# A change to a kernel

A Trainium2 kernel in raw Bass. Each change is traced through the code before it is run; then its result is given, and at the end why.

## The inputs

From the reference program:

~~~python
D_MODEL = 2048
BATCH = 1
SEQ = 256
DEPTH = 1
CHUNK = 64
D_MIX = D_MODEL
D_A = D_MIX // 2
D_B = D_MIX // 4
D_C = D_MIX - D_A - D_B
CONV_A = 3
GMLP_BLOCK = 128
HEADS_B = 4
HEAD_DIM_B = D_B // HEADS_B
CONV_C = 31
D_IN = 3 * D_A + 2 * D_B + 2 * D_C
N_EXPERTS = 32
N_GROUPS = 8
EXPERTS_PER_GROUP = N_EXPERTS // N_GROUPS
TOP_K = 2
D_EXPERT = D_MODEL // 4
MOE_BLOCK = 256
LN_EPS = 1e-5
DEEPNORM_ALPHA = (2 * DEPTH) ** 0.25
DEEPNORM_BETA = (8 * DEPTH) ** -0.25
kernel_name = "hybrid_conv_gmlp_conformer_grouped_moe_deepnorm"
_drawn_inputs = setup_inputs
def setup_inputs(seed: int = 0) -> dict:
    key = jax.random.key(seed)
    ks = jax.random.split(key, 24)
    L, D, E, F = DEPTH, D_MODEL, N_EXPERTS, D_EXPERT
    nrm = lambda k, shape, scale: jax.random.normal(k, shape, jnp.float32) * scale
    return {
        "x": nrm(ks[0], (BATCH, SEQ, D), 1.0),
        "ln_in_g": 1.0 + nrm(ks[1], (D,), 0.02),
        "ln_in_b": nrm(ks[2], (D,), 0.02),
        "w_in": nrm(ks[3], (L, D, D_IN), D ** -0.5),
        "conv_a": nrm(ks[4], (L, CONV_A, D_A), CONV_A ** -0.5),
        "gate_ws": nrm(ks[5], (L, HEADS_B, GMLP_BLOCK, GMLP_BLOCK), GMLP_BLOCK ** -0.5),
        "gate_bs": 1.0 + nrm(ks[6], (L, HEADS_B, GMLP_BLOCK), 0.1),
        "ln_v_g": 1.0 + nrm(ks[7], (L, D_B), 0.02),
        "ln_v_b": nrm(ks[8], (L, D_B), 0.02),
        "conv_c": nrm(ks[9], (L, CONV_C, D_C), CONV_C ** -0.5),
        "conv_c_b": nrm(ks[10], (L, D_C), 0.02),
        "ln_c_g": 1.0 + nrm(ks[11], (L, D_C), 0.02),
        "ln_c_b": nrm(ks[12], (L, D_C), 0.02),
        "w_out": nrm(ks[13], (L, D_MIX, D), DEEPNORM_BETA * D_MIX ** -0.5),
        "ln1_g": 1.0 + nrm(ks[14], (L, D), 0.02),
        "ln1_b": nrm(ks[15], (L, D), 0.02),
        "w_router": nrm(ks[16], (D, E), D ** -0.5),
        "b_router": nrm(ks[17], (E,), 0.01),
        "w1": nrm(ks[18], (L, E, D, F), D ** -0.5),
        "w3": nrm(ks[19], (L, E, D, F), D ** -0.5),
        "w2": nrm(ks[20], (L, E, F, D), DEEPNORM_BETA * F ** -0.5),
        "ln2_g": 1.0 + nrm(ks[21], (L, D), 0.02),
        "ln2_b": nrm(ks[22], (L, D), 0.02),
    }
def setup_inputs(seed=0):
    import zlib
    import numpy as np
    out = dict(_drawn_inputs(seed))
    spreads = {}
    factors = {'ln_v_g': 8.0,
     'ln_v_b': 14.447,
     'conv_c_b': 3.38,
     'ln_c_g': 13.762,
     'ln_c_b': 8.0,
     'ln2_g': 7.641,
     'ln2_b': 7.818}
    for name, (base, spread) in spreads.items():
        noise = np.random.default_rng([zlib.crc32(name.encode()), seed]).standard_normal(out[name].shape)
        drawn = base * np.exp(spread * noise) if base else spread * noise
        out[name] = __import__('jax').numpy.asarray(drawn.astype(out[name].dtype))
    for name, factor in factors.items():
        out[name] = (out[name] * factor).astype(out[name].dtype)
    return out
~~~

## The kernel

This version passes the check below. Parts that the changes do not touch are left out, as marked.

~~~python
from contextlib import ExitStack
import concourse.bass as bass
from concourse import mybir
P = 128
F32 = mybir.dt.float32
F32R = mybir.dt.float32r
I32 = mybir.dt.int32
ALU = mybir.AluOpType
ACT = mybir.ActivationFunctionType
AX_X = mybir.AxisListType.X
EPS = 1e-5
ALPHA = 2.0 ** 0.25
FAR = 1e30
def hybrid_layer(nc, x, ln_in_g, ln_in_b, w_in, conv_a, gate_ws, gate_bs, ln_v_g, ln_v_b,
                 conv_c, conv_c_b, ln_c_g, ln_c_b, w_out, ln1_g, ln1_b, w_router, b_router,
                 w1, w3, w2, ln2_g, ln2_b, out):
    _, SEQ, D = x.shape
    TT = SEQ // P
    KT = D // P
    TAPS_A, D_A = conv_a.shape[1:]
    TAPS_C, D_C = conv_c.shape[1:]
# ... lines 22 to 24 left out
    E = w_router.shape[1]
    FE = w1.shape[3]
    FT = FE // P
    CW = 512
    CT = CW // P
    NG, GE = 8, 4
    CAP = 64
    BLOCKS = SEQ // CAP
    PAIRS = E // 2
    NC = D // CW
    N_IN = w_in.shape[2] // CW
    N_OUT = NC
    N_MIX = N_IN + N_OUT
# ... lines 38 to 41 left out
    ROW_A = TAPS_C + 3
    ROWS = ROW_A + 2 * TAPS_A
# ... lines 44 to 47 left out
    UNITS = KT // UNIT
# ... lines 49 to 65 left out
    with ExitStack() as ctx:
        def sb(name, shape, dt=F32):
            return ctx.enter_context(nc.sbuf_tensor(name, shape, dt))
        def sem(name):
            return ctx.enter_context(nc.semaphore(name))
# ... lines 71 to 75 left out
        area_a = sb("area_a", [P, TT, D])
        area_b = sb("area_b", [P, TT, D])
        c_at = aligned()
        area_c = sb("area_c", [P, KT, SEQ])
        area_d = sb("area_d", [P, KT, SEQ])
        area_g = sb("area_g", [P, 2, D])
        psum = ctx.enter_context(nc.psum_tensor("psum", [P, 8, CW], F32))
# ... lines 83 to 101 left out
        u_cm = quarter(flat_g, 0).rearrange("p (c s) -> p c s", c=CT)
        v_tm = quarter(flat_g, 1).rearrange("p (t c) -> p t c", t=TT)
        yc = quarter(flat_g, 2).rearrange("p (c s) -> p c s", c=CT)
        gate_shift = quarter(flat_g, 3)[:, 0:HEADS * BLK].rearrange("p (h i) -> p h i", h=HEADS)
        at = 0
        smalls = []
        for parts, width in ((CT, PAD_C + SEQ), (CT, PAD_A + SEQ), (1, CW), (CT, ROWS), (HEADS, BLK), (HEADS, BLK),
                             (1, P)):
            smalls.append(slot0[:, at:at + parts * width].rearrange("p (c s) -> p c s", c=parts))
            at += parts * width
        assert at <= UNIT_FLOATS
# ... lines 113 to 119 stand in the diff
        before = sb("before", [P, P])
        slot_no = sb("slot_no", [P, 2 * TT, CAP])
        group_key = sb("group_key", [P, TT, NG])
        expert_key = sb("expert_key", [P, TT, E])
        b_rt = sb("b_rt", [P, E])
        stats = sb("stats", [P, TT, NC, 6])
        mv = sb("mv", [P, TT, 2])
        rstd = sb("rstd", [P, TT, 4])
        v_stats = sb("v_stats", [P, TT, 6])
        c_rstd = sb("c_rstd", [P, 2, SEQ])
        rank = sb("rank", [P, TT, (BLOCKS + 1) * E])
        gate = sb("gate", [P, TT, (BLOCKS + 1) * E])
        one_hot = sb("one_hot", [P, TT, 2, CAP])
        one_hot_g = sb("one_hot_g", [P, TT, 2, CAP])
        one_hot_gt = sb("one_hot_gt", [P, TT, P])
        overflow = sb("overflow", [P, 1], I32)
        flat_d = area_d[:].rearrange("p k s -> p (k s)")
        y_sb = flat_d[:, 0:2 * CW].rearrange("p (b d) -> p b d", b=2)
# ... lines 138 to 151 stand in the diff
        raw_loaded = [sem(f"raw_unit_loaded{i}") for i in range(UNITS)]
        s_ln, ln_turned, ln_chan_ready = sem("ln_rows_loaded_small"), sem("ln_rows_turned"), sem("ln_chan_ready")
        h_cm_ready = [sem(f"h_channel_major_ready{i}") for i in range(2)]
        first_low, in_low_pool = sem("first_low_half_ready"), sem("in_low_pool_ready")
        loaded = [sem(f"expert_unit_loaded{i}") for i in range(SLOTS)]
        high_ready, pool_low, dve_low = sem("high_ready"), sem("pool_low_ready"), sem("dve_low_ready")
        in_high, in_low = sem("in_high_ready"), sem("in_low_ready")
        consts = sem("consts_ready")
        units_done = sem("units_done")
        experts_done = sem("expert_units_done")
        drained = [sem(f"psum_drained{i}") for i in range(3)]
        extra_ready, extra_drained = sem("extra_ready"), sem("extra_drained")
        dve_step = sem("dve_step")
        var_ready, root_ready = sem("var_ready"), sem("root_ready")
        scale_ready, normed, stats_done = sem("norm_scale_ready"), sem("normed"), sem("stats_done")
        h0_ready, vn_ready, conv_c_step = sem("h0_ready"), sem("vn_ready"), sem("conv_c_step")
        z_ready, z_used, y_b_done = sem("z_ready"), sem("z_used"), sem("y_b_done")
# ... lines 169 to 175 stand in the diff
        onehot_ready, gated_ready = sem("onehot_ready"), sem("gated_onehot_ready")
        gather_ready, gather_drained = sem("gather_ready"), sem("gather_drained")
        silu_ready, hidden_ready = sem("silu_ready"), sem("hidden_ready")
        ht_ready, ht_drained = sem("hidden_t_ready"), sem("hidden_t_drained")
        gt_ready, gt_drained = sem("onehot_t_ready"), sem("onehot_t_drained")
        y_ready, y_drained = sem("y_ready"), sem("y_drained")
        comb_ready, comb_added = sem("combined_ready"), sem("combined_added")
        y_out = sem("y_out")
# ... lines 184 to 188 left out
        def spread(row):
            return row.partition_broadcast(P)
        block = ctx.enter_context(nc.Block())
        @block.sync
        def _(sp):
# ... lines 194 to 199 left out
            for u in range(N_UNITS):
                n, q = divmod(u, UNITS)
                if n < N_IN:
                    src = w_in[0][:, in_cols[n]:in_cols[n] + CW]
                else:
                    src = w_out[0][:, (n - N_IN) * CW:(n - N_IN + 1) * CW]
                if u >= UNITS:
                    if u == UNITS:
                        sp.wait_ge(first_low, 1)
                    if q < UNITS - 1:
                        sp.wait_ge(pool_low, pool_lows(u - UNITS + 1))
                    else:
                        sp.wait_ge(dve_low, n)
                sp.dma_start(raw_unit(u), src.rearrange("(q k p) c -> q p k c", q=UNITS, p=P)[q]).then_inc(
                    raw_loaded[q], 16)
                if u == UNITS - 1:
# ... lines 216 to 222 stand in the diff
                for i in range(2):
                    e = 2 * pair + i
                    if j < 8:
                        src = (w1, w3)[j // 4][0, e].rearrange("(q k p) f -> q p k f", q=4, p=P)[j % 4]
                    else:
                        src = w2[0, e].rearrange("(f p) (c d) -> c p f d", p=P, c=NC)[j - 8]
                    sp.dma_start(slot(m)[:, i], src).then_inc(loaded[m % SLOTS], 16)
            load_expert_unit(0, 0, 0)
            sp.wait_ge(pool_low, pool_lows(N_UNITS))
            sp.wait_ge(dve_low, N_MIX)
            load_expert_unit(1, 1, 0)
            load_expert_unit(2, 2, 0)
            sp.wait_ge(units_done, N_UNITS)
# ... lines 236 to 242 stand in the diff
            load_expert_unit(SLOTS - 1, SLOTS - 1, 0)
            with sp.Fori(0, PAIRS // TWO - 1) as i2:
                for n in range(SLOTS, SLOTS + TWO * STEP_UNITS):
                    sp.wait_ge(experts_done, TWO * STEP_UNITS * i2 + n - SLOTS + 1)
                    load_expert_unit(n, n % STEP_UNITS, TWO * i2 + n // STEP_UNITS)
            for m in range((PAIRS - TWO) * STEP_UNITS + SLOTS, PAIRS * STEP_UNITS):
                sp.wait_ge(experts_done, m - SLOTS + 1)
                load_expert_unit(m, m % STEP_UNITS, m // STEP_UNITS)
            sp.wait_ge(flag_ready, 1)
            more = sp.value_load(overflow[0:1, 0:1], min_val=0, max_val=1)
            with sp.If(more > 0):
                with sp.Fori(1, BLOCKS) as b:
# ... lines 255 to 261 left out
            for t in range(TT):
                for h in range(2):
                    sp.wait_ge(y_out, 2 * t + h + 1)
                    cols = slice(h * D // 2, (h + 1) * D // 2)
# ... lines 266 to 304 left out
        def _(pe):
            pe.wait_ge(consts, CONSTS)
            def turn_rows(ready, t):
                for g in range(KT // 4):
                    if g % 2 == 0:
                        pe.wait_ge(ready, 2 * t + g // 2 + 1)
                    for j in range(4):
                        k = 4 * g + j
                        mm = pe.transpose(psum[:, 4 * t + g, j * P:(j + 1) * P],
                                          area_b[:, t, k * P:(k + 1) * P], ident[:])
                    mm.then_inc(extra_ready, 1)
# ... lines 316 to 329 left out
            def channels(n):
# ... lines 331 to 333 left out
                for q in range(UNITS):
# ... lines 335 to 339 left out
                    for k in range(UNIT):
                        kk = UNIT * q + k
                        for c in range(CT):
                            for a, b in PRODUCTS:
                                mm = pe.matmul(o[:, c, :], w[a][:, k, c * P:(c + 1) * P], in_part[b][:, kk, :],
# ... lines 345 to 347 left out
            def tokens(n):
                if n >= 3:
                    pe.wait_ge(drained[n % 3], n // 3)
                o = chunk_psum(n)
                for q in range(UNITS):
                    w = unit(UNITS * n + q)
                    if n == N_IN:
                        pe.wait_ge(in_high, TT * KT // 4 + q + 1)
                        pe.wait_ge(in_low, GROUPS + q + 1)
                    for k in range(UNIT):
                        kk = UNIT * q + k
                        for t in range(TT):
                            for a, b in PRODUCTS:
                                mm = pe.matmul(o[:, t, :], in_part[a][:, kk, t * P:(t + 1) * P], w[b][:, k, :],
                                               start=kk == 0 and a + b == 0, stop=kk == KT - 1 and a == 1)
                    mm.then_inc(units_done, 1)
            channels(0)
            pe.wait_ge(s_small, 16 * 6)
# ... lines 366 to 372 stand in the diff
            mm.then_inc(extra_ready, 1)
            channels(1)
            tokens(2)
# ... lines 376 to 379 left out
            for h in range(HEADS):
                for t in range(TT):
                    mm = pe.matmul(z[:, h, t * P:(t + 1) * P], v_tm[:, t, h * P:(h + 1) * P], ws_t[:, h, :],
                                   start=True, stop=True)
            mm.then_inc(z_ready, 1)
            channels(5)
            pe.wait_ge(z_used, 1)
            pe.wait_ge(conv_c_step, TAPS_C * CT)
            for c in range(CT):
                mm = pe.matmul(psum[:, 6, 0:SEQ], mean_w[:], yc[:, c, :], start=c == 0, stop=c == CT - 1)
            mm.then_inc(c_mean, 1)
            channels(6)
            channels(7)
            pe.wait_ge(c_sq, 1)
            for c in range(CT):
                mm = pe.matmul(psum[:, 7, 0:SEQ], mean_w[:], sigm[:, c, :], start=c == 0, stop=c == CT - 1)
# ... lines 396 to 415 stand in the diff
            pe.matmul(psum[:, 1, E:2 * E], ones[:], picks[:, 0, :], start=True, stop=False)
            pe.matmul(psum[:, 1, E:2 * E], before[:], picks[:, 1, :], start=False, stop=True)
            pe.matmul(psum[:, 1, 2 * E:3 * E], ones[:], picks[:, 0, :], start=True, stop=False)
            pe.matmul(psum[:, 1, 2 * E:3 * E], ones[:], picks[:, 1, :], start=False, stop=True).then_inc(ranks_ready, 1)
            def gather(it):
                pe.wait_ge(onehot_ready, it + 1)
                for g in range(KT // 4):
                    if g >= 2:
                        pe.wait_ge(gather_drained, 4 * it + g - 1)
                    for j in range(4):
                        k = 4 * g + j
                        for t in range(TT):
                            mm = pe.matmul(psum[:, 2 + g % 2, j * P:(j + 1) * P],
# ... lines 429 to 432 left out
            def step(i2, s):
# ... lines 434 to 440 left out
                for j in range(2 * UNITS):
                    w = arrived(j)
                    for k in range(UNIT):
                        kk = UNIT * (j % UNITS) + k
                        for i in range(2):
                            mm = pe.matmul(psum[i * CAP:(i + 1) * CAP, j // UNITS, :],
# ... lines 447 to 452 left out
                for f in range(FT):
                    mm = pe.transpose(psum[:, 2, f * P:(f + 1) * P], hidden[:, f * P:(f + 1) * P], ident[:])
# ... lines 455 to 474 left out
                def combine(c):
# ... lines 476 to 480 left out
                    for t in range(TT):
                        mm = pe.matmul(psum[:, 6 + t, :], one_hot_gt[:, t, :], y_sb[:, c % 2, :],
# ... lines 483 to 508 left out
        def _(act):
            act.dma_start(rows[0:TAPS_C, :], conv_c[0]).then_inc(s_small, 16)
            for r, src in enumerate((conv_c_b, ln_c_g, ln_c_b)):
                act.dma_start(rows[TAPS_C + r:TAPS_C + r + 1, :], src).then_inc(s_small, 16)
            for h in range(2):
                act.dma_start(rows[ROW_A + h * TAPS_A:ROW_A + (h + 1) * TAPS_A, :],
# ... lines 515 to 520 stand in the diff
            def normalise(n):
                for t in range(TT):
                    normalise_tile(n, t)
            def normalise_tile(n, t):
                act.wait_ge(scale_ready, TT * n + t + 1)
                for h in range(2):
                    cols = slice(h * D // 2, (h + 1) * D // 2)
                    act.activation(area_b[:, t, cols], area_a[:, t, cols], ACT.Identity,
                                   scale=rstd[:, t, 2:3], bias=rstd[:, t, 3:4]).then_inc(normed, 1)
# ... lines 530 to 534 left out
            def input_plain(g):
                t, k = divmod(4 * g, KT)
                act.wait_ge(extra_ready, g + 1)
                for j in range(4):
                    ins = act.activation(area_d[:, k + j, t * P:(t + 1) * P], psum[:, g, j * P:(j + 1) * P],
                                         ACT.Identity, scale=ln_chan[:, 0, k + j:k + j + 1],
                                         bias=ln_chan[:, 1, k + j:k + j + 1])
                ins.then_inc(h_cm_ready[1], 1)
            def input_high(g):
                t, k = divmod(4 * g, KT)
                e, n = brought[g]
                act.wait_ge(h_cm_ready[e], n + 1)
                at = slice(k, k + 4), slice(t * P, (t + 1) * P)
                act.activation(in_part[0][:, at[0], at[1]], area_d[:, at[0], at[1]], ACT.Copy).then_inc(in_high, 1)
# ... lines 549 to 556 stand in the diff
            normalise_tile(0, 1)
            for g in in_order:
                if g == 5:
                    input_plain(5)
# ... lines 561 to 563 left out
            def load_rows():
                act.wait_ge(h0_ready, 2 * TT)
                act.dma_start(v_rows[:, 0, :], spread(ln_v_g[0])).then_inc(s_vrow, 16)
                act.dma_start(v_rows[:, 1, :], spread(ln_v_b[0])).then_inc(s_vrow, 16)
                act.dma_start(gate_shift, spread(gate_bs[0])).then_inc(s_vrow, 16)
            def keep_small():
# ... lines 570 to 575 stand in the diff
                act.activation(ws_t[P // 2:P, :, BLK // 2:], wsp[P // 2:P, :, BLK // 2:],
                               ACT.Copy).then_inc(extra_drained, 1)
            def after_chunk(n):
                act.wait_ge(units_done, UNITS * (n + 1))
                if n == 0:
                    act.activation(plain, channel_psum(n), ACT.Copy).then_inc(drained[0], 1)
                elif n == 1:
                    act.activation(sigm, channel_psum(n), ACT.Sigmoid).then_inc(drained[1], 1)
                elif n == 3:
                    act.activation(u_cm, channel_psum(n), ACT.Copy).then_inc(drained[0], 1)
# ... lines 586 to 591 left out
                elif n == 8:
                    act.wait_ge(c_norm, 1)
                    for c in range(CT):
                        act.activation(area_d[:, 12 + c, :], yc[:, c, :], ACT.Silu,
                                       scale=chan[:, c, TAPS_C + 1:TAPS_C + 2],
                                       bias=chan[:, c, TAPS_C + 2:TAPS_C + 3]).then_inc(yc_done, 1)
                elif n == N_IN - 1:
                    for q in range(UNITS):
                        if q == 1:
                            act.wait_ge(drained[0], 4)
                        elif q == 2:
                            act.wait_ge(y_b_done, 1)
# ... lines 604 to 641 stand in the diff
                keep_gathered(it + 1)
                act.wait_ge(ht_ready, it + 1)
                act.activation(hidden_t, psum[:, 2, :].rearrange("p (f s) -> p f s", f=FT),
                               ACT.Copy).then_inc(ht_drained, 1)
                act.wait_ge(gt_ready, it + 1)
                act.activation(one_hot_gt[:], psum[:, 3, 0:TT * P].rearrange("p (t s) -> p t s", t=TT),
                               ACT.Copy).then_inc(gt_drained, 1)
                for c in range(NC):
# ... lines 650 to 652 left out
                    act.activation(y_sb[:, c % 2, :], psum[:, 4 + c % 2, :],
                                   ACT.Copy).then_inc(y_drained, 1)
# ... lines 655 to 659 left out
            with act.If(more > 0):
                with act.Fori(PAIRS, BLOCKS * PAIRS) as it:
                    step(it)
# ... lines 663 to 670 stand in the diff
            v = nc.vector
            steps = [0]
            def link(ins):
                steps[0] += 1
                ins.then_inc(dve_step, 1)
                dve.wait_ge(dve_step, steps[0])
            def variance(t):
                v.tensor_scalar(rstd[:, t, 0], mv[:, t, 1], EPS, None, ALU.add).then_inc(var_ready, 1)
# ... lines 679 to 701 stand in the diff
            for t in range(TT):
                dve.wait_ge(s_x[t], 16)
# ... lines 704 to 713 stand in the diff
                dve.wait_ge(in_high, TT * (q + 1))
                v.tensor_tensor(in_part[1][:, tiles, P:SEQ], area_d[:, tiles, P:SEQ],
                                in_part[0][:, tiles, P:SEQ].bitcast(F32), ALU.subtract).then_inc(in_low, 1)
            def input_plain(g):
                t, k = divmod(4 * g, KT)
                dve.wait_ge(extra_ready, g + 1)
                for j in range(4):
                    ins = v.tensor_scalar(area_d[:, k + j, t * P:(t + 1) * P],
                                          psum[:, g, j * P:(j + 1) * P], ln_chan[:, 0, k + j:k + j + 1],
                                          ln_chan[:, 1, k + j:k + j + 1], ALU.mult, ALU.add)
                ins.then_inc(h_cm_ready[0], 1)
# ... lines 725 to 735 left out
            scale_shift(0, h0_ready)
# ... lines 737 to 739 left out
                high, rest = w_part[u % SPLITS]
                v.tensor_tensor(rest[:], raw_unit(u), high[:].bitcast(F32), ALU.subtract).then_inc(dve_low, 1)
            def glu_product():
# ... lines 743 to 749 stand in the diff
                    for c in range(CT):
                        if k >= 1:
                            dve.wait_ge(conv_c_step, (k - 1) * CT + c + 1)
                        tap = chan[:, c, k:k + 1]
                        src = glu[:, c, k:k + SEQ]
                        if k == 0:
                            ins = v.tensor_scalar(yc[:, c, :], src, tap, chan[:, c, TAPS_C:TAPS_C + 1],
                                                  ALU.mult, ALU.add)
                        else:
                            ins = v.scalar_tensor_tensor(out=yc[:, c, :], in0=src, scalar=tap, in1=yc[:, c, :],
                                                         op0=ALU.mult, op1=ALU.add)
                        ins.then_inc(conv_c_step, 1)
# ... lines 762 to 768 left out
            def v_normalise():
                inverse_root(3, slice(0, TT))
                link(v.tensor_scalar(v_tm[:, 0, :], v_ps[:, 0, :], mv[:, 0, 0:1], rstd[:, 0, 2:3],
                                     ALU.subtract, ALU.mult))
                v.tensor_scalar(v_tm[:, 1, :], v_ps[:, 1, :], mv[:, 1, 0:1], rstd[:, 1, 2:3],
                                ALU.subtract, ALU.mult).then_inc(drained[2], 1)
                dve.wait_ge(drained[2], 1)
                dve.wait_ge(s_vrow, 16 * 4)
                link(v.tensor_tensor(v_tm, v_tm, v_rows[:, 0:1, :].to_broadcast([P, TT, CW]), ALU.mult))
                v.tensor_tensor(v_tm, v_tm, v_rows[:, 1:2, :].to_broadcast([P, TT, CW]),
                                ALU.add).then_inc(vn_ready, 1)
            def gate_b():
# ... lines 781 to 785 left out
                dve.wait_ge(drained[0], 2)
                v.tensor_tensor(area_d[:, 8:12, :], work, u_cm, ALU.mult).then_inc(y_b_done, 1)
            def norm_c_difference():
                dve.wait_ge(c_mean, 1)
                mean = psum[:, 6:7, 0:SEQ].to_broadcast([P, CT, SEQ])
                link(v.tensor_tensor(yc, yc, mean, ALU.subtract))
                v.tensor_tensor(sigm, yc, yc, ALU.mult).then_inc(c_sq, 1)
            def norm_c():
                dve.wait_ge(c_var, 1)
                v.tensor_scalar(c_rstd[:, 0, :], psum[:, 7, 0:SEQ], EPS, None, ALU.add).then_inc(c_varused, 1)
# ... lines 796 to 801 stand in the diff
                dve.wait_ge(drained[1], 2 + a)
                v.tensor_tensor(gated_x[:, :, PAD_A:], plain, channel_psum(n + 1), ALU.mult).then_inc(drained[2], 1)
                dve.wait_ge(drained[2], 2 + a)
                dve.wait_ge(y_b_done, 1)
                first = CT * TAPS_A * a
                for k in range(TAPS_A):
                    for c in range(CT):
                        if k >= 1:
                            dve.wait_ge(conv_step, first + (k - 1) * CT + c + 1)
                        tap = chan[:, c, ROW_A + TAPS_A * a + k:ROW_A + TAPS_A * a + k + 1]
                        src = gated_x[:, c, k:k + SEQ]
                        if k == 0:
                            ins = v.tensor_scalar(work[:, c, :], src, tap, None, ALU.mult)
                        else:
                            ins = v.scalar_tensor_tensor(out=work[:, c, :], in0=src, scalar=tap, in1=work[:, c, :],
# ... lines 817 to 829 left out
            def residual(n):
                dve.wait_ge(units_done, UNITS * (n + 1))
                cols = slice((n - N_IN) * CW, (n - N_IN + 1) * CW)
                for t in range(TT):
                    ins = v.scalar_tensor_tensor(out=area_a[:, t, cols], in0=area_b[:, t, cols], scalar=ALPHA,
                                                 in1=chunk_psum(n)[:, t, :], op0=ALU.mult, op1=ALU.add)
                    if t < TT - 1:
                        link(ins)
                ins.then_inc(drained[n % 3], 1)
                dve.wait_ge(drained[n % 3], n // 3 + 1)
                for t in range(TT):
                    link(v.bn_stats(stats[:, t, n - N_IN, :], area_a[:, t, cols]))
            low(0)
            low(1)
            low(2)
            glu_product()
# ... lines 846 to 854 stand in the diff
            conv_c_taps(23, TAPS_C)
            low(6)
            norm_c_difference()
            conv_a_half(0)
            low(7)
# ... lines 860 to 865 stand in the diff
            low_output(0)
            gate_a(1)
            for q in range(1, UNITS):
                low_output(q)
            low(10)
            for n in range(N_IN, N_MIX):
                if n < N_MIX - 1:
                    low(n + 1)
# ... lines 874 to 888 stand in the diff
            q = tmp.rearrange("p (n g) -> p n g", n=4)
            r = small.rearrange("p (n g) -> p n g", n=4)
            link(v.tensor_tensor(q[:, 0, :], s4[:, :, 0], s4[:, :, 1], ALU.max))
# ... lines 892 to 898 left out
            link(v.tensor_tensor(q[:, 0, :], r[:, 0, :], r[:, 3, :], ALU.add))
# ... lines 900 to 947 left out
            def step(it):
# ... lines 949 to 956 left out
                v.tensor_tensor(hidden, silu_h, psum[:, 1, :], ALU.mult).then_inc(hidden_ready, 1)
                for c in range(NC):
                    dve.wait_ge(comb_ready, 4 * it + c + 1)
                    cols = slice(c * CW, (c + 1) * CW)
                    v.tensor_tensor(area_a[:, 0, cols], area_a[:, 0, cols], psum[:, 6, :], ALU.add)
                    v.tensor_tensor(area_a[:, 1, cols], area_a[:, 1, cols], psum[:, 7, :],
                                    ALU.add).then_inc(comb_added, 1)
# ... lines 964 to 970 stand in the diff
            more = dve.value_load(overflow[0:1, 0:1], min_val=0, max_val=1)
            with dve.If(more > 0):
                with dve.Fori(PAIRS, BLOCKS * PAIRS) as it:
                    step(it)
                dve.wait_ge(stats_done, NC * PAIRS * BLOCKS)
            with dve.Else():
# ... lines 977 to 985 stand in the diff
        "ln2_g", "ln2_b"]
def kernel(**inputs):
    import numpy as _np
# ... lines 989 to 1002 left out
~~~

## The check

Each version is built for the chip and then run in the instruction-level simulator with its race detector on. The run must end, and the outputs must be finite and agree with the reference within bounds. A version can fail by a data race, a semaphore race, a deadlock, NaN or inf, wrong values, a read of memory that it has not written, or a refusal by the build. The simulator fills memory that was never written with NaN and refuses most reads of bytes that still belong to an earlier tile.

## Change 1, to the kernel above

~~~diff
--- before.py
+++ after.py
@@ -113,7 +113,7 @@
         glu, gated_x, rows_all, chan, ws_raw, ws_t, ln_all = smalls
         ln_rows = ln_all[0:2 * KT, 0, :]
         rows = rows_all[0:ROWS, 0, :]
-        ln_chan = sb("ln_chan", [P, 2, KT])
+        ln_chan = sb("ln_chan", [P, 4, KT])
         ident = sb("ident", [P, P])
         ones = sb("ones", [P, P])
         mean_w = sb("mean_w", [P, P])
@@ -138,14 +138,19 @@
         silu_h, hidden, hidden_2, rt_2 = (flat_d[:, n * CW:(n + 1) * CW] for n in (2, 3, 4, 7))
         hidden_t = hidden_2.rearrange("p (f s) -> p f s", f=FT)
         rt = rt_2.rearrange("p (n w) -> p n w", w=TT * E)
-        w_rt = flat_d[:, 5 * CW:6 * CW].rearrange("p (k e) -> p k e", k=KT)
         ln2_scale = area_c[:].rearrange("p k s -> p (k s)")[:, D:2 * D]
         ln2_shift = [flat_d[:, 5 * CW:7 * CW], sb("ln2_shift1", [P, D // 2])[:]]
+        w_rt, w_scaled = (ln2_shift[1][:, n * KT * E:(n + 1) * KT * E].rearrange("p (k e) -> p k e", k=KT)
+                          for n in range(2))
+        w_sums, logit_rows = (one_hot_g[:, t].rearrange("p r e -> p (r e)")[:, 0:2 * E].rearrange(
+            "p (r e) -> p r e", r=2) for t in range(2))
+        logit_bias = one_hot[:].rearrange("p t i s -> p (t i s)")[:, 0:TT * E]
+        assert 2 * KT * E <= D // 2
         slots = [slot0[:]] + [ring[:, i, :] for i in range(SLOTS - 2)] + [flat_g]
         def slot(m):
             return slots[m % SLOTS].rearrange("p (i k f) -> p i k f", i=2, k=UNIT)
         gathered = area_c[:].rearrange("p k s -> p (k s)")[:, 0:KT * P].rearrange("p (k s) -> p k s", k=KT)
-        s_rt, s_g2 = sem("router_weights_loaded"), sem("ln2_shift_loaded")
+        s_rt, s_g2 = sem("router_weights_loaded"), sem("ln2_rows_loaded")
         s_x = [sem(f"x_loaded{t}") for t in range(TT)]
         s_small, s_ws, s_g, s_vrow, s_out = (
             sem(n) for n in ("rows_loaded", "ws_loaded", "ln_rows_loaded", "v_rows_loaded", "stored"))
@@ -169,7 +174,9 @@
         c_mean, c_sq, c_var, c_varused, c_norm, yc_done = (
             sem(n) for n in ("c_mean_ready", "c_squares_ready", "c_var_ready", "c_var_used", "c_normed", "y_c_done"))
         conv_step = sem("conv_a_step")
-        x1_ready, res_ready = sem("x1_ready"), sem("residual_ready")
+        x1_ready = sem("residual_ready")
+        w_sums_ready, rows_summed, rows_kept = sem("w_sums_ready"), sem("rows_summed"), sem("rows_kept")
+        r_turned, r_kept, logits_fixed = sem("sums_turned"), sem("sums_kept"), sem("logits_fixed")
         logits_ready, probs_ready, picks_ready, ranks_ready = (
             sem(n) for n in ("logits_ready", "probs_ready", "picks_ready", "ranks_ready"))
         flag_ready = sem("flag_ready")
@@ -216,7 +223,6 @@
                     sp.dma_start(area_g[:, 0, :], spread(ln_in_g)).then_inc(s_g, 16)
                     sp.dma_start(area_g[:, 1, :], spread(ln_in_b)).then_inc(s_g, 16)
             sp.wait_ge(units_done, UNITS * (N_IN + 1))
-            sp.dma_start(w_rt, w_router.rearrange("(k p) e -> p k e", p=P)).then_inc(s_rt, 16)
             sp.dma_start(area_g[:, 0, :], spread(ln1_g[0])).then_inc(s_g, 16)
             sp.dma_start(area_g[:, 1, :], spread(ln1_b[0])).then_inc(s_g, 16)
             def load_expert_unit(m, j, pair):
@@ -236,7 +242,7 @@
             for m in range(3, SLOTS - 1):
                 load_expert_unit(m, m, 0)
             sp.wait_ge(logits_ready, 1)
-            sp.dma_start(ln2_scale, spread(ln2_g[0])).then_inc(s_g, 16)
+            sp.dma_start(ln2_scale, spread(ln2_g[0])).then_inc(s_g2, 16)
             for h in range(2):
                 sp.dma_start(ln2_shift[h], spread(ln2_b[0][h * D // 2:(h + 1) * D // 2])).then_inc(s_g2, 16)
             sp.wait_ge(x1_ready, 2 * TT)
@@ -366,7 +372,9 @@
             for c in range(CT):
                 mm = pe.transpose(psum[:, 6, c * ROWS:(c + 1) * ROWS], rows[:, c * P:(c + 1) * P],
                                   ident[0:ROWS, 0:ROWS])
-            mm.then_inc(extra_ready, 1)
+            pe.wait_ge(s_ln, 16 * 4)
+            pe.transpose(psum[:, 6, CT * ROWS:CT * ROWS + 2 * KT], ln_rows,
+                         ident[0:2 * KT, 0:2 * KT]).then_inc(extra_ready, 1)
             pe.wait_ge(s_ws, 16)
             for h in range(HEADS):
                 mm = pe.transpose(psum[:, 7, h * P:(h + 1) * P], ws_raw[:, h, :], ident[:])
@@ -396,20 +404,45 @@
             mm.then_inc(c_var, 1)
             channels(8)
             channels(9)
-            for c in range(N_OUT):
-                tokens(N_IN + c)
-            for b in range(3):
-                pe.wait_ge(drained[b], -(-(N_MIX - b) // 3))
-            pe.wait_ge(c_varused, 1)
-            for t in range(TT):
-                turn_rows(x1_ready, t)
-            pe.wait_ge(extra_drained, 2 + TT * KT // 4)
-            pe.wait_ge(s_rt, 16)
-            for t in range(TT):
-                for k in range(KT):
-                    mm = pe.matmul(psum[:, 0, t * E:(t + 1) * E], area_c[:, k, t * P:(t + 1) * P],
-                                   w_rt[:, k, :], start=k == 0, stop=k == KT - 1)
-            mm.then_inc(logits_ready, 1)
+            pe.wait_ge(w_sums_ready, 1)
+            pe.matmul(psum[:, 6, 0:2 * E], ones[:], w_sums.rearrange("p r e -> p (r e)"),
+                      start=True, stop=True).then_inc(rows_summed, 1)
+            def turn_sums(c):
+                n = N_IN + c
+                pe.wait_ge(drained[n % 3], n // 3 + 1)
+                if c == 0:
+                    pe.wait_ge(rows_kept, 1)
+                    pe.wait_ge(c_varused, 1)
+                else:
+                    pe.wait_ge(r_kept, TT * c)
+                for t in range(TT):
+                    for j in range(CT):
+                        at = c * CW + j * P
+                        mm = pe.transpose(psum[:, 6 + t, j * P:(j + 1) * P], area_a[:, t, at:at + P], ident[:])
+                    mm.then_inc(r_turned, 1)
+            def logits(c):
+                if c == 0:
+                    pe.wait_ge(drained[2], 4)
+                pe.wait_ge(r_kept, TT * (c + 1))
+                for j in range(CT):
+                    k = CT * c + j
+                    for t in range(TT):
+                        mm = pe.matmul(psum[:, 4, t * E:(t + 1) * E], area_d[:, k, t * P:(t + 1) * P],
+                                       w_scaled[:, k, :], start=k == 0 and t == 0, stop=k == KT - 1,
+                                       skip_group_check=True)
+                return mm
+            tokens(N_IN)
+            tokens(N_IN + 1)
+            turn_sums(0)
+            tokens(N_IN + 2)
+            turn_sums(1)
+            logits(0)
+            tokens(N_IN + 3)
+            turn_sums(2)
+            logits(1)
+            logits(2)
+            turn_sums(3)
+            logits(3).then_inc(logits_ready, 1)
             pe.wait_ge(picks_ready, 1)
             picks = rt[:, 5, :].rearrange("p (t e) -> p t e", t=TT)
             pe.matmul(psum[:, 1, 0:E], before[:], picks[:, 0, :], start=True, stop=True)
@@ -515,6 +548,7 @@
                               conv_a[0][:, h * CW:(h + 1) * CW]).then_inc(s_small, 16)
             act.dma_start(ws_raw[:], gate_ws[0].rearrange("h i j -> i h j")).then_inc(s_ws, 16)
             act.dma_start(b_rt[:], spread(b_router)).then_inc(s_vrow, 16)
+            act.dma_start(w_rt, w_router.rearrange("(k p) e -> p k e", p=P)).then_inc(s_rt, 16)
             def root(n, t):
                 act.wait_ge(var_ready, n)
                 act.activation(rstd[:, t, 1], rstd[:, t, 0], ACT.Sqrt).then_inc(root_ready, 1)
@@ -549,8 +583,11 @@
             root(1, slice(0, 1))
             normalise_tile(0, 0)
             act.wait_ge(ln_turned, 1)
-            act.activation(ln_chan[:], psum[:, 7, 0:2 * KT].rearrange("p (r k) -> p r k", r=2),
+            act.activation(ln_chan[:, 0:2], psum[:, 7, 0:2 * KT].rearrange("p (r k) -> p r k", r=2),
                            ACT.Copy).then_inc(ln_chan_ready, 1)
+            for r, src in enumerate((ln1_g[0], ln1_b[0])):
+                act.dma_start(ln_rows[r * KT:(r + 1) * KT, :],
+                              src.rearrange("(k p) -> k p", p=P)).then_inc(s_ln, 16)
             act.wait_ge(ln_chan_ready, 1)
             input_plain(1)
             root(2, slice(1, 2))
@@ -570,6 +607,8 @@
                 act.wait_ge(extra_ready, TT * KT // 4 + 1)
                 act.activation(chan[:], psum[:, 6, 0:CT * ROWS].rearrange("p (c r) -> p c r", c=CT),
                                ACT.Copy).then_inc(extra_drained, 1)
+                act.activation(ln_chan[:, 2:4], psum[:, 6, CT * ROWS:CT * ROWS + 2 * KT].rearrange(
+                    "p (r k) -> p r k", r=2), ACT.Copy).then_inc(extra_drained, 1)
                 act.wait_ge(extra_ready, TT * KT // 4 + 2)
                 wsp = psum[:, 7, :].rearrange("p (h i) -> p h i", h=HEADS)
                 act.activation(ws_t[0:P // 2], wsp[0:P // 2], ACT.Copy)
@@ -604,38 +643,46 @@
                         rows_q = slice(4 * q, 4 * q + 4)
                         act.activation(in_part[0][:, rows_q, :], area_d[:, rows_q, :],
                                        ACT.Copy).then_inc(in_high, 1)
+            def keep_sums(c):
+                for t in range(TT):
+                    act.wait_ge(r_turned, TT * c + t + 1)
+                    act.activation(area_d[:, CT * c:CT * (c + 1), t * P:(t + 1) * P],
+                                   psum[:, 6 + t, :].rearrange("p (j s) -> p j s", j=CT),
+                                   ACT.Copy).then_inc(r_kept, 1)
             for u in range(1, N_UNITS):
                 high(u)
                 if u == UNITS - 1:
                     load_rows()
                 if u == UNITS + 2:
                     keep_small()
-                if u == 4 * UNITS + 1:
+                if u == 4 * UNITS - 1:
                     root(3, slice(0, TT))
                 if u == 9 * UNITS - 1:
                     act.wait_ge(c_varused, 1)
                     act.activation(c_rstd[:, 1, :], c_rstd[:, 0, :], ACT.Sqrt).then_inc(root_ready, 1)
+                if u == UNITS * N_IN + 2:
+                    act.wait_ge(rows_summed, 1)
+                    act.activation(logit_rows, psum[:, 6, 0:2 * E].rearrange("p (r e) -> p r e", r=2),
+                                   ACT.Copy).then_inc(rows_kept, 1)
+                for c in range(2):
+                    if u == UNITS * (N_IN + 2 + c) + 2:
+                        keep_sums(c)
                 n, q = divmod(u - 1, UNITS)
                 if q == 0 and 1 <= n <= N_IN:
                     after_chunk(n - 1)
-            for t in range(TT):
-                root(4 + t, slice(t, t + 1))
+            keep_sums(2)
+            keep_sums(3)
+            root(4, slice(0, TT))
+            act.wait_ge(logits_fixed, 1)
+            act.activation(rt[:, 0, :], rt[:, 7, :], ACT.Sigmoid).then_inc(probs_ready, 1)
             normalise(1)
-            for g in range(TT * KT // 4):
-                t, k = divmod(4 * g, KT)
-                act.wait_ge(extra_ready, 2 + TT * KT // 4 + g + 1)
-                act.activation(area_c[:, k:k + 4, t * P:(t + 1) * P],
-                               psum[:, g, :].rearrange("p (j s) -> p j s", j=4), ACT.Copy).then_inc(extra_drained, 1)
-            act.wait_ge(logits_ready, 1)
-            act.activation(rt[:, 0, :], psum[:, 0, 0:TT * E], ACT.Sigmoid).then_inc(probs_ready, 1)
-            for t in range(TT):
-                act.activation(area_a[:, t, :], area_b[:, t, :], ACT.Copy, scale=ALPHA).then_inc(res_ready, 1)
             def keep_gathered(it):
                 for g in range(KT // 4):
                     act.wait_ge(gather_ready, 4 * it + g + 1)
-                    act.activation(gathered[:, 4 * g:4 * g + 4, :],
-                                   psum[:, 2 + g % 2, :].rearrange("p (j s) -> p j s", j=4),
-                                   ACT.Copy).then_inc(gather_drained, 1)
+                    for k in range(4 * g, 4 * g + 4):
+                        ins = act.activation(gathered[:, k, :], psum[:, 2 + g % 2, k % 4 * P:(k % 4 + 1) * P],
+                                             ACT.Identity, scale=ln_chan[:, 2, k:k + 1], bias=ln_chan[:, 3, k:k + 1])
+                    ins.then_inc(gather_drained, 1)
             def step(it):
                 act.wait_ge(experts_done, STEP_UNITS * it + UNITS)
                 act.activation(silu_h, psum[:, 0, :], ACT.Silu).then_inc(silu_ready, 1)
@@ -663,8 +710,7 @@
                 act.nop()
             with act.Else():
                 act.nop()
-            for t in range(TT):
-                root(6 + t, slice(t, t + 1))
+            root(5, slice(0, TT))
             normalise(2)
         @block.vector
         def _(dve):
@@ -679,23 +725,21 @@
             def inverse_root(n, t):
                 dve.wait_ge(root_ready, n)
                 link(v.reciprocal(rstd[:, t, 2], rstd[:, t, 1]))
-            def norm_scale(n, t):
-                one = slice(t, t + 1)
+            def norm_scale(n, one):
                 inverse_root(n, one)
                 v.scalar_tensor_tensor(out=rstd[:, one, 3], in0=mv[:, one, 0], scalar=-1.0, in1=rstd[:, one, 2],
-                                       op0=ALU.mult, op1=ALU.mult).then_inc(scale_ready, 1)
+                                       op0=ALU.mult, op1=ALU.mult).then_inc(scale_ready, one.stop - one.start)
             def scale_shift(n, ready):
                 for t in range(TT):
                     for h in range(2):
                         cols = slice(h * D // 2, (h + 1) * D // 2)
                         dst = area_b[:, t, cols]
                         dve.wait_ge(normed, 2 * TT * n + 2 * t + h + 1)
-                        if n < 2:
-                            dve.wait_ge(s_g, 32 * (n + 1))
+                        if n == 0:
+                            dve.wait_ge(s_g, 32)
                             scale, shift = area_g[:, 0, cols], area_g[:, 1, cols]
                         else:
-                            dve.wait_ge(s_g, 32 * 2 + 16)
-                            dve.wait_ge(s_g2, 32)
+                            dve.wait_ge(s_g2, 16 * 3)
                             scale, shift = ln2_scale[:, cols], ln2_shift[h]
                         link(v.tensor_tensor(dst, dst, scale, ALU.mult))
                         v.tensor_tensor(dst, dst, shift, ALU.add).then_inc(ready, 1)
@@ -704,10 +748,10 @@
                 for c in range(NC):
                     link(v.bn_stats(stats[:, t, c, :], area_a[:, t, c * CW:(c + 1) * CW]))
                     if t == 1 and c == 0:
-                        norm_scale(1, 0)
+                        norm_scale(1, slice(0, 1))
                 link(v.bn_aggr(mv[:, t, :], stats[:, t]))
                 variance(slice(t, t + 1))
-            norm_scale(2, 1)
+            norm_scale(2, slice(1, 2))
             dve.wait_ge(ln_chan_ready, 1)
             def input_low(q):
                 tiles = slice(4 * q, 4 * q + 4)
@@ -743,7 +787,7 @@
                 dve.wait_ge(drained[0], 1)
                 dve.wait_ge(drained[1], 1)
                 dve.wait_ge(consts, CONSTS)
-                dve.wait_ge(extra_drained, 2)
+                dve.wait_ge(extra_drained, 3)
                 link(v.tensor_tensor(glu[:, :, PAD_C:], plain, sigm, ALU.mult))
             def conv_c_taps(first, end):
                 for k in range(first, end):
@@ -796,6 +840,14 @@
                 dve.wait_ge(root_ready, 4)
                 link(v.reciprocal(c_rstd[:, 0, :], c_rstd[:, 1, :]))
                 v.tensor_tensor(yc, yc, c_rstd[:, 0:1, :].to_broadcast([P, CT, SEQ]), ALU.mult).then_inc(c_norm, 1)
+            def router_weights():
+                dve.wait_ge(s_rt, 16)
+                for dst, r in ((w_scaled, 2), (w_rt, 3)):
+                    by = ln_chan[:, r, :].unsqueeze(2).to_broadcast([P, KT, E])
+                    link(v.tensor_tensor(dst, w_rt, by, ALU.mult))
+                link(v.tensor_reduce(w_sums[:, 0, :], w_scaled.rearrange("p k e -> p e k"), AX_X, ALU.add))
+                v.tensor_reduce(w_sums[:, 1, :], w_rt.rearrange("p k e -> p e k"), AX_X,
+                                ALU.add).then_inc(w_sums_ready, 1)
             def conv_a_half(a):
                 n = N_FIRST + 3 * a
                 dve.wait_ge(units_done, UNITS * (n + 2))
@@ -846,9 +898,10 @@
             conv_c_taps(0, 10)
             low(3)
             v_statistics()
-            conv_c_taps(10, 16)
+            conv_c_taps(10, 12)
+            v_normalise()
+            conv_c_taps(12, 16)
             low(4)
-            v_normalise()
             conv_c_taps(16, 23)
             low(5)
             gate_b()
@@ -860,6 +913,7 @@
             gate_a(0)
             low(8)
             norm_c()
+            router_weights()
             low(9)
             conv_a_half(1)
             dve.wait_ge(units_done, UNITS * N_IN)
@@ -874,15 +928,28 @@
                 residual(n)
             for t in range(TT):
                 link(v.bn_aggr(mv[:, t, :], stats[:, t]))
-                variance(slice(t, t + 1))
-            for t in range(TT):
-                norm_scale(5 + t, t)
-            scale_shift(1, x1_ready)
+            variance(slice(0, TT))
+            norm_scale(5, slice(0, TT))
+            dve.wait_ge(scale_ready, TT * 2)
             def tile(n):
                 return rt[:, n, :]
             def t2(ap, w=E):
                 return ap.rearrange("p (t e) -> p t e", t=TT)
             probs, sel, val, pick1, pick2, picks, tmp, small = (tile(n) for n in range(8))
+            dve.wait_ge(rows_kept, 1)
+            for t in range(TT):
+                link(v.scalar_tensor_tensor(out=logit_bias[:, t * E:(t + 1) * E], in0=logit_rows[:, 0, :],
+                                            scalar=rstd[:, t, 3:4], in1=logit_rows[:, 1, :],
+                                            op0=ALU.mult, op1=ALU.add))
+            dve.wait_ge(logits_ready, 1)
+            for t in range(TT):
+                ins = v.scalar_tensor_tensor(out=small[:, t * E:(t + 1) * E], in0=psum[:, 4, t * E:(t + 1) * E],
+                                             scalar=rstd[:, t, 2:3], in1=logit_bias[:, t * E:(t + 1) * E],
+                                             op0=ALU.mult, op1=ALU.add)
+                if t < TT - 1:
+                    link(ins)
+            ins.then_inc(logits_fixed, 1)
+            dve.wait_ge(normed, 2 * TT * 2)
             dve.wait_ge(probs_ready, 1)
             link(v.tensor_tensor(t2(sel), t2(probs), b_rt[:].unsqueeze(1).to_broadcast([P, TT, E]), ALU.add))
             s4 = sel.rearrange("p (g e) -> p g e", e=GE)
@@ -964,7 +1031,16 @@
                     dve.wait_ge(comb_added, 4 * it + c + 1)
                     v.bn_stats(stats[:, 0, c, :], area_a[:, 0, cols])
                     v.bn_stats(stats[:, 1, c, :], area_a[:, 1, cols]).then_inc(stats_done, 1)
-            dve.wait_ge(res_ready, TT)
+            dve.wait_ge(normed, 2 * TT * 2)
+            dve.wait_ge(s_g, 32 * 2)
+            for t in range(TT):
+                for h in range(2):
+                    cols = slice(h * D // 2, (h + 1) * D // 2)
+                    link(v.scalar_tensor_tensor(out=area_a[:, t, cols], in0=area_b[:, t, cols], scalar=ALPHA,
+                                                in1=area_g[:, 0, cols], op0=ALU.mult, op1=ALU.mult))
+                    v.scalar_tensor_tensor(out=area_a[:, t, cols], in0=area_g[:, 1, cols], scalar=ALPHA,
+                                           in1=area_a[:, t, cols], op0=ALU.mult, op1=ALU.add).then_inc(x1_ready, 1)
+            dve.wait_ge(x1_ready, 2 * TT)
             with dve.Fori(0, PAIRS) as it:
                 step(it)
             dve.wait_ge(stats_done, NC * PAIRS)
@@ -977,9 +1053,8 @@
                 dve.nop()
             for t in range(TT):
                 link(v.bn_aggr(mv[:, t, :], stats[:, t]))
-                variance(slice(t, t + 1))
-            for t in range(TT):
-                norm_scale(7 + t, t)
+            variance(slice(0, TT))
+            norm_scale(6, slice(0, TT))
             scale_shift(2, y_out)
 _INS = ["x", "ln_in_g", "ln_in_b", "w_in", "conv_a", "gate_ws", "gate_bs", "ln_v_g", "ln_v_b", "conv_c",
         "conv_c_b", "ln_c_g", "ln_c_b", "w_out", "ln1_g", "ln1_b", "w_router", "b_router", "w1", "w3", "w2",
~~~

### Trace

1. The diff, in order.
 - `ln_chan` goes from [P,2,KT] to [P,4,KT].
 - `w_rt` and `w_scaled` become halves of `ln2_shift1`. `w_sums`/`logit_rows` lie in `one_hot_g`, `logit_bias` in `one_hot`.
 - Semaphores: `res_ready` goes, six names come, and the ln2 scale row moves from `s_g` to `s_g2`.
 - SP: the `w_rt` load leaves; ACT issues it at the start.
 - PE: the ln1 rows are transposed into bank 6. The x1 turn and old logits are replaced by the `ones` sum, `turn_sums` (banks 6, 7) and `logits` (bank 4).
 - ACT: ln1 rows are loaded into `ln_rows`, `keep_small` gets one more copy, `root(3)` moves to u=4*UNITS-1, `keep_sums` is new, and gathered rows get scale and bias.
 - DVE: `norm_scale` takes a slice, `router_weights` is new, `v_normalise` moves up, logits are corrected after the matmul, and the residual base is formed on DVE.

2. Sizes. KT=16, E=32, so `2*KT*E` = 1024 = D//2: `w_rt` and `w_scaled` fill `ln2_shift1` exactly. `one_hot_g[:, t]` holds 128 floats and 64 are used; `logit_bias` uses 64. ROWS = 34+6 = 40, so the new transpose lands at columns 160..191 of bank 6, within 512. `ln_chan` grows 128 bytes; the SBUF total cannot be formed from the printed lines.

3. `ln_rows` reuse. Can the ln1 DMA overwrite rows still being read? ACT issues it after `act.wait_ge(ln_turned, 1)`, by whose name and place PE has turned the old rows (that PE line is not printed). PE then waits `s_ln` ≥ 64, the full sum of four DMAs, so partial counts cannot pass it. `extra_ready` still rises once for this bank, so the 9 and 10 in `keep_small` hold.

4. `extra_drained` now ends at 3 (chan, ln_chan, ws_t). `glu_product` waits for 3. A PE wait of 2 in the omitted lines before z would no longer cover `ws_t`, but z reads `v_tm`, written in `v_normalise`, which DVE runs after the wait for 3. A `vn_ready` wait carries the order; that line is omitted.

5. Does moving `root(3)` deadlock? UNITS=4 (eight w1/w3 units in `2 * UNITS`), so ACT waits `var_ready` 3 at u=15, after `high(15)`. DVE reaches `v_statistics` through `low(3)`, which concerns unit 15, already issued. Chunk 2 is complete because ACT passed `after_chunk(2)` at u=13. DVE's earlier waits, `drained[0]`, `drained[1]` and `extra_drained`, were met at u=5, 9 and 6. There is no cycle, and `v_normalise` then finds `root_ready` 3. Its `s_vrow` 64 comes from `b_rt` plus three loads at u=3.

6. `router_weights`. `s_rt` is awaited. `w_scaled` is written and linked before `w_rt` is multiplied in place by beta, then both are reduced over k. The first reduce is linked and the second increments `w_sums_ready`. `ln_chan[:, 2:4]` comes from step 4. PE sums over partitions with `ones` into bank 6; its earlier `c_mean` content was read before `c_sq`, which PE awaited.

7. `turn_sums`. N_IN=10. For c=0, n=10: `drained[1]` ≥ 4 (chunks 1, 4, 7, 10); c=1: `drained[2]` ≥ 4; c=2: `drained[0]` ≥ 5; c=3: `drained[1]` ≥ 5. `residual` links t=0 and increments on t=1, so both tiles of `area_a` are written. Banks 6 and 7 are freed by `rows_kept` and `c_varused` at c=0, then by `r_kept` ≥ 2, 4, 6.

8. Could ACT, PE and DVE lock together? At u=42 ACT waits `rows_summed`, which needs units through 39 and `router_weights`; both lie before that point. At u=50 it waits `r_turned` 2: PE needs `tokens(11)` (units 44..47) and `residual(10)`, which follows `low(11)`. At u=54 it needs `tokens(12)` (48..51) and `residual(11)`, which precedes `low(13)` on unit 55. Afterwards `keep_sums(2)` and `(3)` alternate with turns 2 and 3; `turn_sums(3)` needs `r_kept` 6, supplied before ACT waits `r_turned` 7. No cycle remains.

9. Is `area_d` still in use when `keep_sums(0)` writes rows 0..3? Its mixer readers are the `in_high` copies on ACT and the `low_output` subtractions. `tokens(10)` awaited all of `in_low` and precedes the turn, which closes this.

10. Bank 4 holds two logits regions in one bank. Only k=0, t=0 has `start`. The Trainium skill's PSUM page states that such a start clears the bits of the whole bank, so the t=1 columns overwrite at k=0 and accumulate after. Chunk 11 used bank 4 and `drained[2]` ≥ 4 is awaited; `tokens(13)` is chunk group 1 and the turns use 6 and 7. No other start hits bank 4 in between.

11. Algebra: rstd·(s·gw) + (−mean·rstd)·Σgw + Σbw equals the logits of the layer norm with gain g and bias b. `rstd` column 3 holds −mean·rstd. `logit_bias` writes are linked; column 3 is awaited through `scale_ready` ≥ 4.

12. Counts. `var_ready` goes 1, 2, 3, 4, 5. `root_ready` goes 1, 2, 3, then 4 (conv c), 5, 6, matching `norm_scale(5…)` and `(6…)`. `scale_ready` goes 1, 2, 4, 6: `normalise(1)` waits 3 and 4, `normalise(2)` 5 and 6. Is an increment of 2 on a compute instruction legal? The Trainium skill's overview gives compute semaphores steps of 1, a usage rule with no stated refusal; the printed lines show no check of the builder. This stays a residual risk rather than a shown fault.

13. `rt` lies in rows 14 and 15 of `area_d`. DVE writes `small` only after `logits_ready`, when PE's last read is complete. ACT's Sigmoid waits `logits_fixed`, and DVE reuses `small` after `probs_ready`. The ln2 loads into `flat_d`, `ln2_shift1` and `area_c` wait for `logits_ready`, so `w_scaled` and the transposed rows are finished with.

14. The removed PE waits: `drained` of all three groups and `c_varused` reappear in `turn_sums`; `s_rt` moves to DVE. Bank 1 (ranks) follows `drained[0]` 5 and banks 2, 3 (gather) follow `drained[1]` 5. Bank 4 is reused only after `picks_ready`, past DVE's read.

15. Gather now takes `area_b` without gain and bias. DVE waits `normed` 8 before the picks, ordering `area_b` for PE. `keep_gathered` applies `ln_chan` rows 2 and 3 with channels on partitions, index k. Empty slots become the bias rather than zero; the gated one-hot drops them at combine.

16. Residual base: `normed` 8 protects `area_a` against ACT, `logits_ready` against PE's transposes. `s_g` 64 makes the ln1 rows present. The two operations are linked, giving ALPHA·(z·g+b). SP overwrites `area_g` as the last slot only after `x1_ready` 4, which these operations now give. DVE forms it before its step loop without waiting on PE's steps, so SP is not starved.

17. The ln2 rows sum to 48 on `s_g2`, awaited in full. Nothing printed shows a fault. The riskiest new access is `keep_sums` writing `area_d` while token matmuls still run, closed by `pe.wait_ge(in_low, GROUPS + q + 1)` ahead of the turns. The remaining doubts are the increment of 2 and near ties in routing; the forecast is a pass.

Verdict before the run: it passes the check (chance of passing: 82 in 100).

### Result

The version passed the check.

## Why change 1 passed

A near version failed with a semaphore race:

~~~text
SemaphoreRace: DVE (I-5397) waits for semaphore $106 ln_rows_loaded >= 64, which can be met by SP (I-176) (incremented it to 48), SP (I-177) (incremented it to 64) and also by SP (I-177) (incremented it to 64), SP (I-196) (incremented it to 80): on hardware the wait may pass after either.
~~~

From that version to this one:

~~~diff
--- before.py
+++ after.py
@@ -151,5 +151,5 @@
             return slots[m % SLOTS].rearrange("p (i k f) -> p i k f", i=2, k=UNIT)
         gathered = area_c[:].rearrange("p k s -> p (k s)")[:, 0:KT * P].rearrange("p (k s) -> p k s", k=KT)
-        s_rt, s_g2 = sem("router_weights_loaded"), sem("ln2_shift_loaded")
+        s_rt, s_g2 = sem("router_weights_loaded"), sem("ln2_rows_loaded")
         s_x = [sem(f"x_loaded{t}") for t in range(TT)]
         s_small, s_ws, s_g, s_vrow, s_out = (
@@ -243,5 +243,5 @@
                 load_expert_unit(m, m, 0)
             sp.wait_ge(logits_ready, 1)
-            sp.dma_start(ln2_scale, spread(ln2_g[0])).then_inc(s_g, 16)
+            sp.dma_start(ln2_scale, spread(ln2_g[0])).then_inc(s_g2, 16)
             for h in range(2):
                 sp.dma_start(ln2_shift[h], spread(ln2_b[0][h * D // 2:(h + 1) * D // 2])).then_inc(s_g2, 16)
@@ -740,6 +740,5 @@
                             scale, shift = area_g[:, 0, cols], area_g[:, 1, cols]
                         else:
-                            dve.wait_ge(s_g, 32 * 2 + 16)
-                            dve.wait_ge(s_g2, 32)
+                            dve.wait_ge(s_g2, 16 * 3)
                             scale, shift = ln2_scale[:, cols], ln2_shift[h]
                         link(v.tensor_tensor(dst, dst, scale, ALU.mult))
~~~

The easiest place to break is the layer-norm row semaphore `s_g`. The change moves DVE's `dve.wait_ge(s_g, 32 * 2)` to the residual base, after its `logits_ready` wait. SP's ln2 loads also follow `sp.wait_ge(logits_ready, 1)`, so nothing orders that DVE wait against them.

In the near version the `ln2_scale` DMA still incremented `s_g`. The message says the wait for 64 can be met by I-176 and I-177 (48, 64) or by I-177 and I-196 (64, 80). I-176 and I-177 are likely the ln1 rows and I-196 likely `ln2_scale`. The rule comes from the message, and the skill's DMA page agrees: with DMAs in flight sharing a semaphore, a count can fill before the earlier DMA has landed, so `area_g` might be read stale.

In this version `sp.dma_start(ln2_scale, spread(ln2_g[0])).then_inc(s_g2, 16)` keeps `s_g` to two ln_in and two ln1 loads, 64 in all. The wait needs them all. `s_g2` gets three loads, 48, awaited in full.

The kernel before the change shared `s_g` safely: `scale_shift(1, x1_ready)` waited for 64 before `x1_ready`, and `turn_rows`, the logits and `logits_ready` came before SP's load.

The trace in hindsight. The forecast was right. Steps 16 and 17 decided it, only partly: step 16 says "`s_g` 64 makes the ln1 rows present" and step 17 "The ln2 rows sum to 48 on `s_g2`", but neither says that a load still counted on `s_g` would make the moved wait ambiguous. `keep_sums` was named the riskiest access instead.



Steps 3 and 4 rest partly on left-out PE lines, and the bank map in steps 10 and 14 on `chunk_psum`, also left out. Step 14 omits the removed `extra_drained` wait; it guarded the old `area_c` copies. The pass settles the doubts over the increment of 2 and routing near ties for this check; a chip run is not run.

To carry over. When a change moves a wait on a DMA semaphore later, list every DMA that increments it and check that each one the wait does not count is ordered after the wait or after the increments that the wait counts; otherwise give that DMA its own semaphore.
